# A change to a kernel

A Trainium2 kernel in raw Bass. Each change is traced through the code before it is run; then its result is given, and at the end why.

## The inputs

From the reference program:

~~~python
D_MODEL = 2048
BATCH = 1
SEQ = 256
DEPTH = 2
D_MIX = D_MODEL
ATTN_HEAD_DIM = 64
ATTN_Q_HEADS = (D_MIX // 2) // ATTN_HEAD_DIM
ATTN_KV_HEADS = ATTN_Q_HEADS // 8
ATTN_Q_WIDTH = ATTN_Q_HEADS * ATTN_HEAD_DIM
ATTN_KV_WIDTH = ATTN_KV_HEADS * ATTN_HEAD_DIM
WINDOW = 128
ATTN_BLOCK = WINDOW
ROPE_THETA = 10000.0
HGRN_HEAD_DIM = 128
HGRN_HEADS = (D_MIX // 4) // HGRN_HEAD_DIM
HGRN_WIDTH = HGRN_HEADS * HGRN_HEAD_DIM
MLSTM_HEAD_DIM = 128
MLSTM_HEADS = (D_MIX // 4) // MLSTM_HEAD_DIM
MLSTM_WIDTH = MLSTM_HEADS * MLSTM_HEAD_DIM
MLSTM_CONV = 4
CHUNK = 64
IN_SIZES = (ATTN_Q_WIDTH, ATTN_KV_WIDTH, ATTN_KV_WIDTH,
            HGRN_WIDTH, HGRN_WIDTH, HGRN_WIDTH, HGRN_WIDTH,
            2 * MLSTM_WIDTH, MLSTM_WIDTH, MLSTM_WIDTH, MLSTM_HEADS, MLSTM_HEADS)
IN_DIM = sum(IN_SIZES)
MIX_OUT = ATTN_Q_WIDTH + HGRN_WIDTH + MLSTM_WIDTH
PEER_HEADS = 8
PEER_NKEYS = 128
PEER_EXPERTS = PEER_NKEYS * PEER_NKEYS
PEER_TOPK = 16
PEER_KEY_DIM = 256
TINY = 1e-30
def setup_inputs(seed: int = 0) -> dict:
    key = jax.random.key(seed)
    ks = jax.random.split(key, 17)
    def nrm(k, shape, scale):
        return jax.random.normal(k, shape, jnp.float32) * scale
    return {
        'x': nrm(ks[0], (BATCH, SEQ, D_MODEL), 1.0),
        'norm_mix': 1.0 + nrm(ks[1], (DEPTH, D_MODEL), 0.02),
        'w_in': nrm(ks[2], (DEPTH, D_MODEL, IN_DIM), D_MODEL ** -0.5),
        'w_out': nrm(ks[3], (DEPTH, MIX_OUT, D_MODEL), MIX_OUT ** -0.5),
        'attn_sinks': nrm(ks[4], (DEPTH, ATTN_Q_HEADS), 0.5),
        'hgrn_lb_logits': nrm(ks[5], (DEPTH, HGRN_WIDTH), 0.5),
        'hgrn_out_norm': 1.0 + nrm(ks[6], (DEPTH, HGRN_WIDTH), 0.02),
        'mlstm_conv': nrm(ks[7], (DEPTH, MLSTM_CONV, 2 * MLSTM_WIDTH), MLSTM_CONV ** -0.5),
        'mlstm_i_bias': nrm(ks[8], (DEPTH, MLSTM_HEADS), 0.1),
        'mlstm_f_bias': jnp.linspace(3.0, 6.0, MLSTM_HEADS, dtype=jnp.float32)[None, :]
                        + nrm(ks[9], (DEPTH, MLSTM_HEADS), 0.1),
        'norm_ffn': 1.0 + nrm(ks[10], (DEPTH, D_MODEL), 0.02),
        'peer_query': nrm(ks[11], (DEPTH, D_MODEL, PEER_HEADS * PEER_KEY_DIM), D_MODEL ** -0.5),
        'peer_sub_keys': nrm(ks[12], (DEPTH, 2, PEER_HEADS, PEER_NKEYS, PEER_KEY_DIM // 2),
                             (PEER_KEY_DIM // 2) ** -0.5),
        'peer_u': nrm(ks[13], (DEPTH, PEER_EXPERTS, D_MODEL), D_MODEL ** -0.5),
        'peer_v': nrm(ks[14], (DEPTH, PEER_EXPERTS, D_MODEL), PEER_TOPK ** -0.5),
        'norm_final': 1.0 + nrm(ks[15], (D_MODEL,), 0.02),
    }
def setup_inputs(seed=0):
    import zlib
    import numpy as np
    out = dict(_drawn_inputs(seed))
    spreads = {}
    factors = {'attn_sinks': 4.618,
     'hgrn_out_norm': 3.004,
     'mlstm_i_bias': 22.761,
     'norm_final': 7.534,
     'norm_ffn': 2.808}
    for name, (base, spread) in spreads.items():
        noise = np.random.default_rng([zlib.crc32(name.encode()), seed]).standard_normal(out[name].shape)
        drawn = base * np.exp(spread * noise) if base else spread * noise
        out[name] = jnp.asarray(drawn.astype(out[name].dtype))
    for name, factor in factors.items():
        out[name] = (out[name] * factor).astype(out[name].dtype)
    return out
~~~

## The kernel

This version passes the check below. Parts that the changes do not touch are left out, as marked.

~~~python
from contextlib import ExitStack
import numpy as np
import concourse.bass as bass
from concourse import mybir
ALU = mybir.AluOpType
ACT = mybir.ActivationFunctionType
F32 = mybir.dt.float32
F32R = mybir.dt.float32r
U32 = mybir.dt.uint32
I32 = mybir.dt.int32
AX_X = mybir.AxisListType.X
P = 128
SEQ, D, DEPTH = 256, 2048, 2
NB = SEQ // P
NC = D // P
# ... lines 16 to 19 left out
HEADS, NKEYS, TOPK = 8, 128, 16
EXPERTS = NKEYS * NKEYS
FLOOR = 2.0 ** -60
COLS = dict(qa=0, ka=1024, va=1152, qh=1280, fh=1792, ih=2304, gh=2816, qkm=3328, vm=4352, om=4864, gates=5376)
# ... lines 24 to 33 left out
QPIECES = HEADS // 2 * QP
# ... lines 35 to 41 left out
RING = 4
VECTOR_ROWS = TOPK // 2
U_ROWS = GROUPS * TOPK + VECTOR_ROWS
V_ROWS = GROUPS * TOPK - VECTOR_ROWS
U_TURNS, V_TURNS = U_ROWS // RING - 1, V_ROWS // RING
# ... lines 47 to 49 left out
for _name, _n in (("ident", P), ("causal", P), ("levels", NL * P), ("window", 2 * P), ("cos", NB * 32),
                  ("sin", NB * 32), ("pick", NH * P), ("iota", TOPK)):
# ... lines 52 to 54 left out
def constants():
# ... lines 56 to 74 left out
    put("iota", np.arange(TOPK)[None, :])
    return c
class Signal:
    def __init__(self, sem, per_layer, start=0):
        self.sem, self.per_layer, self.start = sem, per_layer, start
    def upto(self, layer, n):
        return layer * self.per_layer + (n + self.start)
def trunk(nc, x, norm_mix, w_in, w_out, attn_sinks, hgrn_lb_logits, hgrn_out_norm, mlstm_conv, mlstm_i_bias,
          mlstm_f_bias, norm_ffn, peer_query, peer_sub_keys, peer_u, peer_v, norm_final, consts, out):
    with ExitStack() as ctx:
        def sb(name, shape, dt=F32):
            return ctx.enter_context(nc.sbuf_tensor(name, shape, dt))
        def signal(name, per_layer, start=0):
            return Signal(ctx.enter_context(nc.semaphore(name)), per_layer, start)
# ... lines 89 to 95 left out
        keysT = sb("keysT", [P, 2 * HEADS, NKEYS])
        gain = sb("gain", [P, D])
        work = sb("work", [P, 4 * NC * 256])
        PS = ctx.enter_context(nc.psum_tensor("PS", [P, 8, 512], F32))
        ones = sb("ones", [P, P])
        diag = sb("diag", [P, RING, P])
# ... lines 102 to 114 left out
        rstd = sb("rstd", [P, NB])
# ... lines 116 to 124 left out
        layer_base = sb("layer_base", [P, 1])
        idx_u = [sb(f"idx_u{b}", [P, TOPK], U32) for b in range(NB)]
# ... lines 127 to 130 left out
        tops = sb("tops", [P, TOPK])
        gsum = sb("gsum", [P, 2])
        def const(name):
            a, b = CONST[name]
            return cst[:, a:b]
        ident = const("ident")
# ... lines 137 to 151 left out
        hgain = keysT[:, 0:4, :].rearrange("p a n -> p (a n)").unsqueeze(1)
# ... lines 153 to 167 left out
        urow = [region(i * D, D) for i in range(RING)]
        vrow = [region((RING + i) * D, D) for i in range(RING)]
# ... lines 170 to 173 left out
        first_raw = region(RING * D, QP * D).rearrange("p (c n) -> p c n", c=NC)
# ... lines 175 to 178 left out
        topif = tk[:, 64:96].rearrange("p (s k) -> p s k", s=2)
        sel = tk[:, 96:112].bitcast(U32)
        selhl = tk[:, 112:144].bitcast(U32).rearrange("p (s k) -> p s k", s=2)
        selhlf = tk[:, 144:176].rearrange("p (s k) -> p s k", s=2)
        selidx = tk[:, 176:208].rearrange("p (s k) -> p s k", s=2)
        idxf = tk[:, 208:224]
        texp = tk[:, 224:240]
        left = tk[:, 240:496].rearrange("p (s n) -> p s n", s=2)
        cand = tk[:, 496:752]
        cand2 = tk[:, 752:1008]
        hot = tk[:, 1008:1520].rearrange("p (s k j) -> p s k j", s=2, k=TOPK)
        def u_turn(l, g, k):
            first = g == 0 and k < RING
            return (l * U_TURNS + g * (TOPK // RING) + k // RING + (1 if first else 0)) * 16
# ... lines 193 to 207 left out
        def bank(i, n=1):
# ... lines 209 to 229 left out
        sumsq_ready = signal("sumsq_ready", 3, start=1)
        var_ready = signal("var_ready", 3, start=1)
        std_ready = signal("std_ready", 3, start=1)
# ... lines 233 to 286 left out
        first_turned = signal("first_turned", NB)
        first_taken = signal("first_taken", NB)
        first_keyed = signal("first_keyed", NB)
        keys_turned = signal("keys_turned", 4)
        keys_taken = signal("keys_taken", 4)
        query_done = signal("query_done", QPIECES, start=1)
        query_taken = signal("query_taken", QTAKES)
        keyed = signal("keyed", HEADS - 1, start=1)
# ... lines 295 to 300 stand in the diff
        second_u_loaded = [signal(f"second_u_loaded{i}", 16) for i in range(RING)]
        v_loaded = [signal(f"v_loaded{i}", V_TURNS * 16) for i in range(RING)]
        u_free = signal("u_free", U_ROWS, start=RING)
        v_free = signal("v_free", V_ROWS, start=RING)
        dotted = signal("dotted", GROUPS)
        gelued = signal("gelued", GROUPS)
        act_ready = signal("act_ready", GROUPS)
        diag_ready = signal("diag_ready", V_ROWS)
# ... lines 309 to 318 left out
        def _(sp):
# ... lines 320 to 323 left out
            for l in range(DEPTH):
                def load_piece(p):
# ... lines 326 to 333 left out
                    if j == KV:
                        g = COLS["gates"]
                        sp.dma_start(dst[:, :, m:n], src[:, :, g:g + 2 * NH]).then_inc(raw_loaded[p % RAWS].sem, 16)
                stop_until(sp, "sp", vidx_ready.sem, vidx_ready.upto(l, 0))
                sp.dma_start(gain[:].unsqueeze(1), layer_of(norm_mix, l).partition_broadcast(P)).then_inc(gain_loaded.sem, 16)
# ... lines 339 to 359 left out
                sp.dma_start(ffn_gain.unsqueeze(1), layer_of(norm_ffn, l).partition_broadcast(P)).then_inc(gain_loaded.sem, 16)
# ... lines 361 to 376 left out
            for b, n, part in ((0, 2, slice(0, D)), (1, 4, slice(0, D // 2)), (1, 6, slice(D // 2, D))):
# ... lines 378 to 381 left out
        def _(pe):
            for s in (pieces_used, query_done, keyed):
# ... lines 384 to 391 left out
            def turn_mix(l, f):
                g, b = mix_tile(f)
                if l > 0 and f == 0:
                    pe.wait_ge(top_taken.sem, top_taken.upto(l, 0))
# ... lines 396 to 399 left out
            def products(dst, left, right, first, last):
                for i, (a, b) in enumerate(((0, 0), (0, 1), (1, 0))):
                    mm = pe.matmul(dst, left[a], right[b], start=(first and i == 0), stop=(last and i == 2))
                return mm
            def project(l, p):
# ... lines 405 to 410 left out
                for i in range(QC):
                    c = QC * q + i
                    first, last = c == 0, c == NC - 1
                    if name in ("fh", "qh", "qkm0", "qkm1"):
                        d = dst.rearrange("p b (m t) -> p (b m) t", m=2)
                        for m in range(4):
                            mm = products(d[:, m, :], [x[:, i, m * P:(m + 1) * P] for x in w], [x[:, c, :] for x in h],
                                          first and m % 2 == 0, last and m % 2 == 1)
                    else:
                        for b in range(NB):
                            mm = products(dst[:, b, 0:n], [x[:, c, b * P:(b + 1) * P] for x in h], [x[:, i, :] for x in w], first, last)
                mm.then_inc(pieces_used.sem, 1)
            for l in range(DEPTH):
# ... lines 424 to 428 left out
                def level(i):
                    if i == NL:
                        pe.wait_ge(level_taken.sem, level_taken.upto(l, NL))
                        d = bank(4, 2).rearrange("p (b h t) -> p b h t", h=NH, b=NB)
                        for h in range(NH):
                            for b in range(NB):
                                r = slice(b * P, (b + 1) * P)
# ... lines 436 to 473 left out
                def scores(n):
# ... lines 475 to 482 left out
                    for i in range(nh):
                        h = h0 + i
                        r = slice(DH * (h % 2), DH * (h % 2) + DH)
# ... lines 486 to 631 left out
                            mm = pe.matmul(PS[:, 2 + b, 0:256], ht[x][:, c, b * P:(b + 1) * P], first_w[c // (NC // 2)][y][:, c % (NC // 2), :],
                                           start=(c == 0 and (x, y) == (0, 0)), stop=(c == NC - 1 and (x, y) == (1, 0)))
                    return mm
                def turn_first(b):
                    pe.wait_ge(first_natural.sem, first_natural.upto(l, b + 1))
                    for s in range(2):
                        t = pe.transpose(PS[:, 6, s * SEQ + b * P:s * SEQ + (b + 1) * P],
                                         qp_odd[:, (2 * b + s) * P:(2 * b + s + 1) * P], ident)
                    t.then_inc(first_turned.sem, 1)
                def key_first(b):
                    pe.wait_ge(first_taken.sem, first_taken.upto(l, b + 1))
                    if b == 0:
                        pe.wait_ge(top_taken.sem, top_taken.upto(l, 0))
                    for s in range(2):
                        mm = pe.matmul(PS[:, 5, (2 * b + s) * P:(2 * b + s + 1) * P], qpT[0][:, s * SEQ + b * P:s * SEQ + (b + 1) * P],
                                       keysT[:, s * HEADS, :], start=True, stop=True)
                    mm.then_inc(first_keyed.sem, 1)
                def query_odd(s):
                    pe.wait_ge(wq_lo_ready.sem, wq_lo_ready.upto(l, 3 + s))
                    for i in range(NC // 2):
                        c = NC // 2 * s + i
                        for m in range(2):
                            mm = products(q_out[:, 2 + m, :], [x[:, i, m * P:(m + 1) * P] for x in first_w[s]], [x[:, c, :] for x in ht],
                                          c == 0 and m == 0, c == NC - 1 and m == 1)
                    mm.then_inc(query_done.sem, 1)
                def query(i, q):
# ... lines 658 to 664 left out
                    mm.then_inc(query_done.sem, 1)
                def key_scores(h, r, takes):
                    pe.wait_ge(query_taken.sem, query_taken.upto(l, takes))
                    pe.wait_ge(top_taken.sem, top_taken.upto(l, h * NB))
# ... lines 669 to 674 left out
                def sum_rows(h, b, k, last=False):
# ... lines 676 to 680 left out
                    pe.wait_ge(v_loaded[n % RING].sem, (l * V_TURNS + g * (TOPK // RING) + n // RING) * 16 + 16)
                    for j in range(4):
                        mm = pe.matmul(PS[:, j, :], diag[:, n % RING, :], vrow[n % RING][:, j * 512:(j + 1) * 512],
# ... lines 684 to 703 left out
                first_block(1, range(2, NC // 2), every).then_inc(query_done.sem, 1)
                pe.wait_ge(turned_dve.sem, turned_dve.upto(l, 16 + NB * NO))
                first_block(1, range(NC // 2, NC), every).then_inc(query_done.sem, 1)
# ... lines 707 to 736 left out
        def _(act):
# ... lines 738 to 744 left out
            def round_piece(l, p):
# ... lines 746 to 748 left out
                elif p == 0:
                    act.wait_ge(query_done.sem, query_done.upto(l, 0))
# ... lines 751 to 757 left out
            act.activation(hn[:, 0, :], xs[:, 0, :], ACT.Square, accum_out=ss[:, 0:1]).then_inc(sumsq_ready.sem, 1)
            act.wait_ge(var_ready.sem, 1)
            act.activation(rms[:], ss[:], ACT.Sqrt).then_inc(std_ready.sem, 1)
            round_piece(0, 0)
            take_mix(0, range(8))
            for l in range(DEPTH):
# ... lines 764 to 768 left out
                def drain(j):
                    round_to(4 * j + 6)
                    act.wait_ge(pieces_used.sem, pieces_used.upto(l, 4 * (j + 1)))
                    name = SLABS[j][0]
                    p = pair(j)
                    pt = p.rearrange("p b (m t) -> p (b m) t", m=2)
                    if name == "fh":
                        act.activation(cum, pt, ACT.Sigmoid)
                        a = act.activation(kk, pt, ACT.Sigmoid, scale=-1.0)
                    elif name == "qh":
                        a = act.activation(silq, pt, ACT.Silu)
                    elif name in ("qa0", "qa1"):
                        c = 512 * int(name[2])
                        a = act.activation(qraw[:, :, c:c + 512], p, ACT.Copy)
                    elif name == "kv":
                        act.activation(gnat[:], p[:, :, 256:256 + 2 * NH], ACT.Copy)
                        a = act.activation(kvraw, p[:, :, 0:256], ACT.Copy)
                    elif name in ("qkm0", "qkm1"):
                        m = 4 * int(name[3])
                        a = act.activation(cin[:, m:m + 4, :], pt, ACT.Copy)
                    elif name == "ih":
                        a = act.activation(vh, p, ACT.Copy)
                    elif name == "vm":
                        a = act.activation(vaug[:, :, :, 0:P], p.rearrange("p b (h n) -> p b h n", h=NH), ACT.Copy)
                    elif name == "gh":
                        a = act.activation(gsilu, p, ACT.Silu)
                    else:
                        a = act.activation(om_sig, p, ACT.Sigmoid)
                    a.then_inc(drained.sem, 1)
# ... lines 798 to 890 left out
                def round_first(j):
                    r, s = j // 2, j % 2
                    if r == 0:
                        for q in range(2 * s, 2 * s + 2):
                            act.wait_ge(first_loaded[q].sem, first_loaded[q].upto(l, 16))
                        act.wait_ge(pieces_used.sem, pieces_used.upto(l, PIECES - 2 + s))
                    else:
                        act.wait_ge(query_done.sem, query_done.upto(l, j - 1))
                    act.activation(hi[s][:].rearrange("p (c n) -> p c n", c=NC // 2).bitcast(F32R),
                                   first_raw[:, s * NC // 2:(s + 1) * NC // 2, 256 * r:256 * (r + 1)], ACT.Copy).then_inc(wq_hi_ready.sem, 1)
                def round_query(i, q):
                    act.wait_ge(wq_loaded.sem, wq_loaded.upto(l, 16 * (QP * i + q + 1)))
                    act.wait_ge(query_done.sem, query_done.upto(l, QP * i + QP + q - 1))
# ... lines 904 to 919 left out
                def take_natural(b):
                    act.activation(qp_odd[:, b * SEQ:(b + 1) * SEQ], PS[:, 2 + b, 0:SEQ], ACT.Copy).then_inc(first_natural.sem, 1)
                def take_first(b):
                    act.wait_ge(first_turned.sem, first_turned.upto(l, b + 1))
                    q, t = (x.rearrange("p (s t) -> p s t", s=2)[:, :, b * P:(b + 1) * P] for x in (qpT[0], bank(6)))
                    act.activation(q, t, ACT.Copy).then_inc(first_taken.sem, 1)
# ... lines 926 to 932 left out
                round_first(0)
                take_slab(2)
                round_first(1)
                act.wait_ge(pieces_used.sem, pieces_used.upto(l, PIECES))
                take_block(NO - 1, 0)
                act.wait_ge(last_taken.sem, last_taken.upto(l, 1))
                square_block(NO - 1, 0)
                act.wait_ge(first_done.sem, first_done.upto(l, 1))
                take_natural(0)
                take_block(NO - 1, 1)
                take_first(0)
# ... lines 944 to 954 stand in the diff
                def take_query(i):
                    act.wait_ge(query_done.sem, query_done.upto(l, QP * i + 2 * QP))
                    act.activation(qpT[0], bank(6), ACT.Copy)
                    act.activation(qpT[1], bank(7), ACT.Copy).then_inc(query_taken.sem, 1)
                def gate_exp(h, b):
                    act.wait_ge(tops_ready.sem, l * GROUPS + h * NB + b + 1)
                    act.activation(texp, tops[:], ACT.Exp, bias=gsum[:, 0:1], scale=rstd[:, b:b + 1], accum_out=gsum[:, 1:2]).then_inc(gate_exped.sem, 1)
                def gelu(h, b):
                    act.wait_ge(dotted.sem, l * GROUPS + h * NB + b + 1)
                    act.activation(act_k[:, b, :], pre[:, b, :], ACT.Gelu, scale=rstd[:, b:b + 1]).then_inc(gelued.sem, 1)
                def diagonals(h, b, ks, last=False):
                    g = h * NB + b
                    if ks[0] == 0:
                        act.wait_ge(act_ready.sem, l * GROUPS + g + 1)
                    for k in ks:
                        n = k // 2 if last else k
                        act.wait_ge(v_free.sem, v_free.upto(l, g * TOPK + n - RING + 1))
                        act.activation(diag[:, n % RING, :], ident, ACT.Copy, scale=act_k[:, b, k:k + 1]).then_inc(diag_ready.sem, 1)
                def act_head(h, r, i=None):
# ... lines 974 to 984 left out
                    if i is not None and r == 0:
                        round_query(i, 1)
                    diagonals(h, 1, range(2, 8))
                    gate_exp(h + 1, 1)
                    diagonals(h, 1, range(8, 12))
                    if i is not None and r == 0:
                        round_query(i, 2)
# ... lines 992 to 998 stand in the diff
                with act.Fori(0, HEADS // 2 - 1) as i:
                    for r in range(2):
                        act_head(2 * i + r, r, i)
                act_head(HEADS - 2, 0)
                diagonals(HEADS - 1, 0, range(8))
                if l + 1 < DEPTH:
                    round_piece(l + 1, 0)
# ... lines 1006 to 1010 left out
                act.activation(hn[:, 0, :], xs[:, 0, :], ACT.Square, accum_out=ss[:, 0:1]).then_inc(sumsq_ready.sem, 1)
                act.wait_ge(var_ready.sem, var_ready.upto(l, 2))
                act.activation(rms[:, 0:1], ss[:, 0:1], ACT.Sqrt).then_inc(std_ready.sem, 1)
# ... lines 1014 to 1016 left out
                for o in range(NO):
                    cols = slice(o * 512, (o + 1) * 512)
                    act.wait_ge(x1_final.sem, x1_final.upto(l, o + 1))
                    a = act.activation(hn[:, 1, cols], xs[:, 1, cols], ACT.Square, accum_out=ssq[:, 1, o:o + 1])
                a.then_inc(sumsq_ready.sem, 1)
                act.wait_ge(var_ready.sem, var_ready.upto(l, 3))
                act.activation(rms[:, 1:2], ss[:, 1:2], ACT.Sqrt).then_inc(std_ready.sem, 1)
# ... lines 1024 to 1027 left out
        def _(pool):
            tables = {"u": peer_u.rearrange("l e d -> (l e) d"), "v": peer_v.rearrange("l e d -> (l e) d")}
            for l in range(DEPTH):
                def row(table, idx, dst, free, count, loaded):
                    stop_until(pool, "pool", free.sem, free.upto(l, count))
                    pool.indirect_dma_start(out=dst, out_offset=None, in_=tables[table],
                                            in_offset=bass.IndirectOffsetOnAxis(ap=idx, axis=0)).then_inc(loaded.sem, 16)
                def fetch_u(h, b, k):
                    g = h * NB + b
                    if k == 0:
                        pool.wait_ge(idx_ready.sem, idx_ready.upto(l, g + 1))
                    row("u", idx_u[b][:, k:k + 1], urow[k % RING], u_free, g * TOPK + k - RING + 1, u_loaded[k % RING])
                def fetch_v(h, b, k):
                    g = h * NB + b
                    if k == 0:
                        pool.wait_ge(vidx_ready.sem, vidx_ready.upto(l, g + 1))
                    row("v", idx_v[b][:, k:k + 1], vrow[k % RING], v_free, g * TOPK + k - RING + 1, v_loaded[k % RING])
                def fetch_last(k):
                    n, i = k // 2, k // 2 % RING
                    if k == 0:
                        pool.wait_ge(vidx_ready.sem, vidx_ready.upto(l, GROUPS))
                    if k % 2 == 0:
# ... lines 1050 to 1060 stand in the diff
                for k in range(RING):
                    row("v", idx_v[0][:, k:k + 1], vrow[k], u_free, RING + k + 1, v_loaded[k])
                for k in range(3 * RING, TOPK):
                    fetch_u(0, 0, k)
                for k in range(TOPK):
                    fetch_u(0, 1, k)
                    if k >= RING:
                        fetch_v(0, 0, k)
                with pool.Fori(0, HEADS - 1) as h:
                    for k in range(TOPK):
                        fetch_u(h + 1, 0, k)
                        fetch_v(h, 1, k)
                    for k in range(TOPK):
                        fetch_u(h + 1, 1, k)
# ... lines 1075 to 1078 left out
        def _(dve):
            def bc(ap, shape):
                return ap.to_broadcast(shape)
            for s in (u_free, v_free, gain_used, wq_lo_ready, small_used, top_taken, vidx_ready, sum_taken):
                dve.sem_inc(s.sem, s.start)
            dve.memset(ones[:], 1.0)
            dve.memset(layer_base[:], 0.0)
# ... lines 1086 to 1097 left out
            dve.tensor_tensor(lbt[:, 0, :], z[:, 0, :], z[:, 1, :], ALU.add)
# ... lines 1099 to 1101 left out
            for i in range(DEPTH):
                dve.tensor_tensor(lbt[:, 2 + i, :], z[:, i, :], lbt[:, 1, :], ALU.mult)
            dve.drain()
            dve.tensor_tensor(lbt[:, 0, :], lbt[:, 2, :], lbt[:, 3, :], ALU.add)
# ... lines 1106 to 1109 left out
            dve.tensor_scalar(lb_all[:, 1], z, -1.0, 1.0, ALU.mult, ALU.add)
            dve.drain()
            def variance(b, stage):
                dve.wait_ge(sumsq_ready.sem, stage)
                if b is not None and b == 1:
                    dve.tensor_reduce(ss[:, 1:2], ssq[:, 1:2, :], AX_X, ALU.add)
                    dve.drain()
                cols = slice(0, NB) if b is None else slice(b, b + 1)
                dve.tensor_scalar(ss[:, cols], ss[:, cols], 1.0 / D, EPS, ALU.mult, ALU.add).then_inc(var_ready.sem, 1)
            def invert(b, stage):
                cols = slice(0, NB) if b is None else slice(b, b + 1)
                dve.wait_ge(std_ready.sem, stage)
                dve.reciprocal(rstd[:, cols], rms[:, cols])
                dve.drain()
            def normalise(l, b):
                dve.wait_ge(gain_loaded.sem, gain_loaded.upto(l, 16))
                n = D // 2 if b == 0 else 512
                for a in range(0, D, n):
                    dve.scalar_tensor_tensor(out=hn[:, b, a:a + n], in0=xs[:, b, a:a + n], scalar=rstd[:, b:b + 1], in1=gain[:, a:a + n],
                                             op0=ALU.mult, op1=ALU.mult).then_inc(normed.sem, 1)
# ... lines 1130 to 1146 left out
            dve.tensor_tensor_reduce(hn[:, 1, :], xs[:, 1, :], xs[:, 1, :], 1.0, 0.0, ALU.mult, ALU.add, ss[:, 1:2])
            dve.drain()
            variance(None, 1)
            invert(None, 1)
# ... lines 1151 to 1155 left out
            for l in range(DEPTH):
# ... lines 1157 to 1165 left out
                dve.tensor_scalar(sinks8[:], sinks[:, 0, :], DH ** 0.5, None, ALU.mult)
# ... lines 1167 to 1173 left out
                dve.tensor_tensor(kk, kk, bc(lb[:, 1, :].unsqueeze(2), [P, NH, SEQ]), ALU.mult)
                for h in range(NH):
                    dve.tensor_scalar(cum[:, h, :], cum[:, h, :], lb[:, 1, h:h + 1], lb[:, 0, h:h + 1], ALU.mult, ALU.add)
# ... lines 1177 to 1184 left out
                dve.tensor_tensor(cum, cum, wts[0], ALU.add)
                dve.drain()
                for h in range(NH):
                    for b in range(NB):
                        r = cum[:, h, b * P:(b + 1) * P]
                        dve.tensor_tensor_scan(r, ones[:], r, 0.0, ALU.mult, ALU.add)
# ... lines 1191 to 1194 left out
                def difference(i):
                    w = wts[i % 2]
                    if i < NL:
                        L = LEVELS[i]
                        (cl, cr), (wl, wr) = halves(cum, L), halves(w, L)
                        m = bc(cl[:, :, L - 1:L], [P, NH * SEQ // (2 * L), L])
                        dve.tensor_tensor(wl, m, cl, ALU.subtract)
                        d = dve.tensor_tensor(wr, cr, m, ALU.subtract)
                    else:
                        d = dve.tensor_tensor(w[:, :, 0:P], bc(cum[:, :, P - 1:P], [P, NH, P]), cum[:, :, 0:P], ALU.subtract)
                    d.then_inc(level_diff.sem, 1)
                def weigh(i):
# ... lines 1207 to 1213 left out
                    else:
                        right, left = ([a[:, :, t] for a in (o, x, w)]
                                       for o, x, t in ((qa_w, silq, slice(P, SEQ)), (kk_w, kk, slice(0, P))))
                    dve.tensor_tensor(*right, ALU.mult)
                    dve.tensor_tensor(*left, ALU.mult).then_inc(level_ops.sem, 1)
                def take_level(i):
                    stop_until(dve, "dve", level_scored.sem, level_scored.upto(l, i + 1))
                    o = hsc[:, 0:2].rearrange("p b h t -> p (b h t)")
                    if i < NL:
# ... lines 1223 to 1225 left out
                        m = m.bitcast(I32).unsqueeze(1).to_broadcast([P, NB * NH, n, L])
                        o = o.rearrange("p (x g u) -> p x g u", x=NB * NH, u=2 * L)[:, :, :, L:2 * L]
                        d = PS[:, 4 + i % 2, :].rearrange("p (x g u) -> p x g u", x=NB * NH, u=L)
                    else:
                        m = ident.bitcast(I32).unsqueeze(1).to_broadcast([P, NB * NH, P])
# ... lines 1231 to 1241 left out
                for i in range(NL + 1):
# ... lines 1243 to 1248 left out
                    if i == NL - 1:
                        dve.wait_ge(drained.sem, drained.upto(l, 3))
                        dve.tensor_tensor(gnat[:], gnat[:], bc(gate_bias[:], [P, NB, 2 * NH]), ALU.add).then_inc(gates_nat.sem, 1)
                take_level(NL)
                split_to(LEVEL_STEP[NL] + 3)
                cs = [const(n).rearrange("p (b f) -> p b f", b=NB).unsqueeze(2) for n in ("cos", "sin")]
                def rotate(x1, x2, r1, r2, n, tmp, pieces=0):
                    cos, sin = (bc(c, [P, NB, n, 32]) for c in cs)
                    dve.tensor_tensor(r1, x1, cos, ALU.mult)
                    dve.tensor_tensor(tmp, x2, sin, ALU.mult)
                    dve.tensor_tensor(r2, x2, cos, ALU.mult)
# ... lines 1260 to 1263 left out
                    dve.tensor_tensor(tmp, x1, sin, ALU.mult)
                    dve.drain()
                    dve.tensor_tensor(r2, r2, tmp, ALU.add)
# ... lines 1267 to 1275 left out
                dve.tensor_tensor_scan(R[5], ones[0:NH, 0:1].to_broadcast([NH, SEQ]), R[1], 0.0, ALU.mult, ALU.add)
# ... lines 1277 to 1281 left out
                dve.scalar_tensor_tensor(out=R[4], in0=R[5], scalar=-1.0, in1=R[3], op0=ALU.mult, op1=ALU.subtract)
# ... lines 1283 to 1292 left out
                for i in range(2):
                    split_to(22 + i)
                    dve.wait_ge(drained.sem, drained.upto(l, 4 + i))
                    hs = slice(8 * i, 8 * i + 8)
# ... lines 1297 to 1304 left out
                def soft(n):
                    b, h0, nh = BATCHES[n]
                    hs = slice(h0, h0 + nh)
# ... lines 1308 to 1311 left out
                    m = const("window")[:, 0:2 * P] if b == 1 else const("window")[:, P:2 * P]
                    pr = probs.rearrange("p (h s) -> p h s", h=nh)
                    for r in range(2):
                        dve.tensor_tensor(pr.rearrange("p (j r) s -> p r j s", r=2)[:, r],
                                          PS[:, 6 + r, :].rearrange("p (j s) -> p j s", j=nh // 2),
                                          bc(m.unsqueeze(1), [P, nh // 2, (b + 1) * P]), ALU.add)
                    dve.drain()
                    dve.tensor_reduce(mx[:, b, hs], pr, AX_X, ALU.max)
# ... lines 1320 to 1322 left out
                    dve.tensor_scalar(nmx[:, b, hs], mx[:, b, hs], -DH ** -0.5, None, ALU.mult)
                    dve.drain()
                    dve.tensor_tensor(esink[:, b, hs], nmx[:, b, hs], sinks[:, 0, hs], ALU.add)
                    dve.drain().then_inc(masked.sem, 1)
                def take_probs(n):
                    b, h0, nh = BATCHES[n]
                    hs = slice(h0, h0 + nh)
                    split_to(27 + 2 * n)
                    dve.wait_ge(exped.sem, exped.upto(l, n + 1))
                    dve.tensor_tensor(rinv[:, b, hs], rowsum[:, b, hs], esink[:, b, hs], ALU.add)
# ... lines 1333 to 1336 left out
                    dve.tensor_tensor(pr, pr, bc(rinv[:, b, hs].unsqueeze(2), [P, nh, (b + 1) * P]), ALU.mult
# ... lines 1338 to 1343 left out
                def convolve(i):
# ... lines 1345 to 1348 left out
                    for j in range(CONV):
                        s = CONV - 1 - j
                        for m in tiles:
                            w = conv_w[:, j, m:m + 1]
                            if j == 0:
                                dve.tensor_scalar(cout[:, m, s:], cin[:, m, 0:SEQ - s], w, None, ALU.mult)
                            else:
                                dve.scalar_tensor_tensor(out=cout[:, m, s:], in0=cin[:, m, 0:SEQ - s], scalar=w,
                                                         in1=cout[:, m, s:], op0=ALU.mult, op1=ALU.add)
# ... lines 1358 to 1378 left out
                for a in (0, SEQ):
                    dve.tensor_tensor(mw[:, :, a:a + P], mw[:, :, a:a + P], bc(const("causal").unsqueeze(1), [P, NH, P]), ALU.mult)
                dve.drain()
                for i in range(2):
# ... lines 1383 to 1385 left out
                    for j in range(2):
                        dve.scalar_tensor_tensor(out=mp[:, 2 * i + j, :], in0=PS[:, base + j, 0:SEQ + P], scalar=P ** -0.5,
                                                 in1=mw[:, 2 * i + j, :], op0=ALU.mult, op1=ALU.mult)
# ... lines 1389 to 1394 left out
                dve.scalar_tensor_tensor(out=dn, in0=dn, scalar=-1.0, in1=dn, op0=ALU.mult, op1=ALU.max)
# ... lines 1396 to 1401 left out
                for b in range(NB):
                    dve.tensor_tensor(ym[:, b, :].rearrange("p (k i n) -> p k i n", k=2, i=2), weighted[:, 2 * b:2 * b + 2, :, 0:P],
                                      bc(den[:, b, :].rearrange("p (k i) -> p k i", i=2).unsqueeze(3), [P, 2, 2, P]), ALU.mult)
# ... lines 1405 to 1407 left out
                dve.tensor_tensor(gsilu, gsilu, bc(hgain, [P, NB, 512]), ALU.mult)
                split_to(44)
                dve.wait_ge(hgrn_sq.sem, hgrn_sq.upto(l, 1))
                dve.tensor_reduce(hss[:], osq, AX_X, ALU.add)
                dve.drain()
                dve.tensor_scalar(hss[:], hss[:], 1.0 / P, EPS, ALU.mult, ALU.add).then_inc(hgrn_var.sem, 1)
# ... lines 1414 to 1427 left out
                dve.tensor_tensor(yh.rearrange("p b (h n) -> p b h n", h=NH), PS[:, 4:6, :].rearrange("p b (h n) -> p b h n", h=NH),
                                  bc(hss[:].unsqueeze(3), [P, NB, NH, P]), ALU.mult)
                dve.drain()
                dve.tensor_tensor(yh, yh, gsilu, ALU.mult)
# ... lines 1432 to 1436 left out
                dve.tensor_tensor(ym, ym, om_sig, ALU.mult)
# ... lines 1438 to 1453 left out
                def take_out(o):
                    cols = slice(o * 512, (o + 1) * 512)
                    dve.wait_ge(pieces_used.sem, pieces_used.upto(l, 4 * (NS + o + 1)))
                    dve.tensor_tensor(xs[:, :, cols], xs[:, :, cols], pair(NS + o), ALU.add).then_inc(out_taken.sem, 1)
                    dve.drain()
                    dve.wait_ge(gain_loaded.sem, gain_loaded.upto(l, 32))
                    dve.tensor_tensor(hn[:, :, cols], xs[:, :, cols], bc(ffn_gain[:, cols].unsqueeze(1), [P, NB, 512]),
                                      ALU.mult).then_inc(slab_ready.sem, 1)
                def take_last(b):
                    cols = slice((NO - 1) * 512, D)
                    dve.tensor_tensor(xs[:, b, cols], xs[:, b, cols], pair(NS + NO - 1)[:, b, :], ALU.add).then_inc(last_taken.sem, 1)
                    dve.drain()
                    dve.tensor_tensor(hn[:, b, cols], xs[:, b, cols], ffn_gain[:, cols], ALU.mult).then_inc(last_ready.sem, 1)
# ... lines 1467 to 1489 left out
                def mean_square():
                    dve.wait_ge(sumsq_ready.sem, sumsq_ready.upto(l, 1))
                    dve.tensor_reduce(ss[:], ssq[:], AX_X, ALU.add)
                    dve.drain()
                    dve.tensor_scalar(ss[:], ss[:], 1.0 / D, EPS, ALU.mult, ALU.add).then_inc(var_ready.sem, 1)
                def top16(vals, idx, src, spare):
                    dve.max(vals[:, 0:8], src)
                    dve.drain()
                    dve.max_index(idx[:, 0:8], vals[:, 0:8], src)
                    dve.match_replace(spare, vals[:, 0:8], src, -3.0e38)
# ... lines 1500 to 1502 left out
                    dve.max_index(idx[:, 8:16], vals[:, 8:16], spare)
# ... lines 1504 to 1506 left out
                def choose_first(h, b, first=False):
                    if first:
                        dve.wait_ge(first_keyed.sem, first_keyed.upto(l, b + 1))
                    elif b == 0:
                        dve.wait_ge(keyed.sem, keyed.upto(l, h))
                    top_keys(b, 0)
                def choose_second(h, b):
                    top_keys(b, 1)
                    dve.drain().then_inc(top_taken.sem, 1)
                    dve.tensor_tensor(cand.rearrange("p (i j) -> p i j", i=TOPK), bc(topv[:, 0, :].unsqueeze(2), k3),
# ... lines 1517 to 1529 stand in the diff
                    dve.tensor_scalar(selhl[:, 1, :], sel, 15, None, ALU.bitwise_and)
                    dve.drain()
                    dve.tensor_copy(selhlf, selhl)
                    dve.drain()
                    for s in range(2):
                        dve.tensor_tensor(hot[:, s], bc(selhlf[:, s, :].unsqueeze(2), k3),
                                          bc(const("iota").unsqueeze(1), k3), ALU.is_equal)
                    dve.drain()
                    for s in range(2):
                        dve.tensor_tensor(hot[:, s], hot[:, s], bc(topif[:, s, :].unsqueeze(1), k3), ALU.mult)
                    dve.drain()
                def choose_rows(h, b):
                    dve.tensor_reduce(selidx, hot, AX_X, ALU.add)
                    dve.drain()
                    dve.scalar_tensor_tensor(out=idxf, in0=selidx[:, 0, :], scalar=float(NKEYS), in1=selidx[:, 1, :],
                                             op0=ALU.mult, op1=ALU.add)
# ... lines 1546 to 1562 stand in the diff
                    g = h * NB + b
                    for k in ks:
                        if g == 0 and RING <= k < 2 * RING:
                            dve.wait_ge(second_u_loaded[k % RING].sem, second_u_loaded[k % RING].upto(l, 16))
                            r = vrow[k % RING]
                        else:
                            dve.wait_ge(u_loaded[k % RING].sem, u_turn(l, g, k))
                            r = urow[k % RING]
                        dve.tensor_tensor_reduce(r, r, hn[:, b, :], 1.0, 0.0, ALU.mult, ALU.add, pre[:, b, k:k + 1]
                                                 ).then_inc(u_free.sem, 1)
                def dots_between(h, b, k, hc, bc_, *first):
                    dots(h, b, [k])
                    choose_first(hc, bc_, *first)
# ... lines 1576 to 1582 stand in the diff
                    choose_rows(hc, bc_)
                def activate(h, b):
                    dve.drain().then_inc(dotted.sem, 1)
                    dve.wait_ge(gelued.sem, l * GROUPS + h * NB + b + 1)
                    dve.tensor_tensor(act_k[:, b, :], act_k[:, b, :], gate[:, b, :], ALU.mult).then_inc(act_ready.sem, 1)
                def take_sum(h, b):
                    dve.wait_ge(v_free.sem, v_free.upto(l, (h * NB + b + 1) * TOPK))
                    dve.tensor_tensor(xs[:, b, :], xs[:, b, :], bank(0, 4), ALU.add)
                    return dve.drain().then_inc(sum_taken.sem, 1)
                def take_last_sum():
                    dve.wait_ge(v_free.sem, v_free.upto(l, V_ROWS))
                    for o in range(NO):
                        r = xs[:, NB - 1, o * 512:(o + 1) * 512]
                        dve.tensor_tensor(r, r, bank(o), ALU.add).then_inc(x1_final.sem, 1)
                    dve.drain().then_inc(sum_taken.sem, 1)
                def add_row(n):
                    dve.wait_ge(u_loaded[n % RING].sem, u_turn(l, GROUPS, n))
                    r = xs[:, NB - 1, :]
                    dve.scalar_tensor_tensor(out=r, in0=urow[n % RING], scalar=act_k[:, NB - 1, 2 * n + 1:2 * n + 2], in1=r,
                                             op0=ALU.mult, op1=ALU.add)
                    dve.drain().then_inc(u_free.sem, 1)
                def dve_head(h, r, i=None):
                    dots(h, 1, range(0, 2))
                    if i is not None:
                        split_query(i, 3 * r)
                    dots(h, 1, range(2, 7))
                    dots_between(h, 1, 7, h + 1, 0)
                    v_indices(h, 1)
                    dots(h, 1, range(12, TOPK))
                    activate(h, 1)
                    take_sum(h, 0)
                    dots(h + 1, 0, range(0, 2))
                    if i is not None and r == 0:
                        split_query(i, 1)
                    dots(h + 1, 0, range(2, 5))
                    dots_between(h + 1, 0, 5, h + 1, 1)
                    v_indices(h + 1, 0)
                    dots(h + 1, 0, range(10, 13))
                    if i is not None and r == 0:
                        split_query(i, 2)
# ... lines 1623 to 1634 stand in the diff
                        dve_head(2 * i + r, r, i)
                dve_head(HEADS - 2, 0)
                v_indices(HEADS - 1, 1)
                dots(HEADS - 1, 1, range(8))
                if l + 1 < DEPTH:
                    split_piece(l + 1, 0)
                dots(HEADS - 1, 1, range(8, TOPK))
                activate(HEADS - 1, 1)
                take_sum(HEADS - 1, 0)
                dve.drain().then_inc(x0_final.sem, 1)
                dve.tensor_scalar(layer_base[:], layer_base[:], float(EXPERTS), None, ALU.add)
                add_row(0)
                add_row(1)
                variance(0, sumsq_ready.upto(l, 2))
                add_row(2)
                invert(0, std_ready.upto(l, 2))
# ... lines 1651 to 1663 left out
                variance(1, sumsq_ready.upto(l, 3))
                invert(1, std_ready.upto(l, 3))
# ... lines 1666 to 1687 left out
~~~

## The check

Each version is built for the chip and then run in the instruction-level simulator with its race detector on. The run must end, and the outputs must be finite and agree with the reference within bounds. A version can fail by a data race, a semaphore race, a deadlock, NaN or inf, wrong values, a read of memory that it has not written, or a refusal by the build. The simulator fills memory that was never written with NaN and refuses most reads of bytes that still belong to an earlier tile.

## Change 1, to the kernel above

~~~diff
--- before.py
+++ after.py
@@ -295,6 +295,7 @@
         top_taken = signal("top_taken", GROUPS, start=1)
         tops_ready = signal("tops_ready", GROUPS)
         gate_exped = signal("gate_exped", GROUPS)
+        eight_ready = signal("eight_ready", 1)
         idx_ready = signal("idx_ready", GROUPS)
         vidx_ready = signal("vidx_ready", GROUPS, start=1)
         u_loaded = [signal(f"u_loaded{i}", U_TURNS * 16) for i in range(RING)]
@@ -944,11 +945,12 @@
                 act.wait_ge(last_taken.sem, last_taken.upto(l, 2))
                 square_block(NO - 1, 1).then_inc(sumsq_ready.sem, 1)
                 round_first(2)
+                act.wait_ge(query_done.sem, query_done.upto(l, 2))
+                take_natural(1)
+                round_first(3)
+                take_first(1)
                 act.wait_ge(var_ready.sem, var_ready.upto(l, 1))
                 act.activation(rms[:], ss[:], ACT.Sqrt).then_inc(std_ready.sem, 1)
-                act.wait_ge(query_done.sem, query_done.upto(l, 2))
-                take_natural(1)
-                take_first(1)
                 def take_odd():
                     act.wait_ge(query_done.sem, query_done.upto(l, 4))
                     act.activation(qpT[1], bank(7), ACT.Copy).then_inc(query_taken.sem, 1)
@@ -992,7 +994,6 @@
                     diagonals(h, 1, range(12, TOPK))
                     gelu(h + 1, 0)
                 gate_exp(0, 0)
-                round_first(3)
                 take_odd()
                 gate_exp(0, 1)
                 gelu(0, 0)
@@ -1050,11 +1051,13 @@
                         row("v", idx_v[NB - 1][:, k:k + 1], vrow[i], v_free, LAST_V + n - RING + 1, v_loaded[i])
                     else:
                         row("v", idx_v[NB - 1][:, k:k + 1], urow[i], u_free, GROUPS * TOPK + n - RING + 1, u_loaded[i])
+                pool.wait_ge(eight_ready.sem, eight_ready.upto(l, 1))
                 for k in range(RING):
-                    fetch_u(0, 0, k)
+                    row("u", idx_u[0][:, k:k + 1], urow[k], u_free, k - RING + 1, u_loaded[k])
                 stop_until(pool, "pool", wq_lo_ready.sem, wq_lo_ready.upto(l, QP))
                 for k in range(RING, 2 * RING):
                     row("u", idx_u[0][:, k:k + 1], vrow[k % RING], v_free, k - 2 * RING + 1, second_u_loaded[k % RING])
+                pool.wait_ge(idx_ready.sem, idx_ready.upto(l, 1))
                 for k in range(2 * RING, 3 * RING):
                     row("u", idx_u[0][:, k:k + 1], urow[k % RING], u_free, k - 2 * RING + 1, u_loaded[k % RING])
                 pool.wait_ge(vidx_ready.sem, vidx_ready.upto(l, 1))
@@ -1517,13 +1520,9 @@
                                       bc(topv[:, 1, :].unsqueeze(1), k3), ALU.add)
                     dve.tensor_copy(topif, topi)
                     dve.drain()
-                def choose_pairs(h, b, first=False):
-                    if first and b == 0:
-                        mean_square()
+                def choose_pairs(h, b):
                     top16(tops[:], sel, cand, cand2)
                     dve.drain()
-                    if first and b == 0:
-                        invert(None, std_ready.upto(l, 1))
                     dve.tensor_scalar(gsum[:, 0:1], tops[:, 0:1], rstd[:, b:b + 1], -1.0, ALU.mult, ALU.mult).then_inc(tops_ready.sem, 1)
                 def choose_halves(h, b):
                     dve.tensor_scalar(selhl[:, 0, :], sel, 4, None, ALU.logical_shift_right)
@@ -1546,17 +1545,54 @@
                     dve.drain()
                     dve.tensor_scalar(idx_u[b][:], idxf, layer_base[:, 0:1], None, ALU.add)
                     dve.drain().then_inc(idx_ready.sem, 1)
+                    gates(h, b)
+                def eight(n):
+                    ks = slice(8 * n, 8 * n + 8)
+                    k8 = [P, 8, TOPK]
+                    dve.tensor_scalar(selhl[:, 0, ks], sel[:, ks], 4, None, ALU.logical_shift_right)
+                    dve.tensor_scalar(selhl[:, 1, ks], sel[:, ks], 15, None, ALU.bitwise_and)
+                    dve.drain()
+                    dve.tensor_copy(selhlf[:, :, ks], selhl[:, :, ks])
+                    dve.drain()
+                    for s in range(2):
+                        dve.tensor_tensor(hot[:, s, ks], bc(selhlf[:, s, ks].unsqueeze(2), k8),
+                                          bc(const("iota").unsqueeze(1), k8), ALU.is_equal)
+                    dve.drain()
+                    for s in range(2):
+                        dve.tensor_tensor(hot[:, s, ks], hot[:, s, ks], bc(topif[:, s, :].unsqueeze(1), k8), ALU.mult)
+                    dve.drain()
+                    dve.tensor_reduce(selidx[:, :, ks], hot[:, :, ks], AX_X, ALU.add)
+                    dve.drain()
+                    dve.scalar_tensor_tensor(out=idxf[:, ks], in0=selidx[:, 0, ks], scalar=float(NKEYS), in1=selidx[:, 1, ks],
+                                             op0=ALU.mult, op1=ALU.add)
+                    dve.drain()
+                    dve.tensor_scalar(idx_u[0][:, ks], idxf[:, ks], layer_base[:, 0:1], None, ALU.add)
+                    return dve.drain()
+                def gates(h, b):
                     dve.wait_ge(gate_exped.sem, l * GROUPS + h * NB + b + 1)
                     dve.reciprocal(gsum[:, 1:2], gsum[:, 1:2])
                     dve.drain()
                     dve.tensor_scalar(gate[:, b, :], texp, gsum[:, 1:2], None, ALU.mult)
                     dve.drain()
-                def choose(h, b, first=False):
-                    choose_first(h, b, first)
-                    choose_second(h, b)
-                    choose_pairs(h, b, first)
-                    choose_halves(h, b)
-                    choose_rows(h, b)
+                def choose_early():
+                    choose_first(0, 0, True)
+                    choose_second(0, 0)
+                    dve.max(tops[:, 0:8], cand)
+                    dve.drain()
+                    dve.max_index(sel[:, 0:8], tops[:, 0:8], cand)
+                    dve.drain()
+                    dve.wait_ge(sumsq_ready.sem, sumsq_ready.upto(l, 1))
+                    eight(0).then_inc(eight_ready.sem, 1)
+                    dve.match_replace(cand2, tops[:, 0:8], cand, -3.0e38)
+                    dve.drain()
+                    dve.max(tops[:, 8:16], cand2)
+                    dve.drain()
+                    dve.max_index(sel[:, 8:16], tops[:, 8:16], cand2)
+                    dve.drain()
+                    eight(1).then_inc(idx_ready.sem, 1)
+                    mean_square()
+                    invert(None, std_ready.upto(l, 1))
+                    dve.tensor_scalar(gsum[:, 0:1], tops[:, 0:1], rstd[:, 0:1], -1.0, ALU.mult, ALU.mult).then_inc(tops_ready.sem, 1)
                 def v_indices(h, b):
                     dve.tensor_copy(idx_v[b][:], idx_u[b][:]).then_inc(vidx_ready.sem, 1)
                 def dots(h, b, ks):
@@ -1576,7 +1612,7 @@
                     dots(h, b, [k + 1])
                     choose_second(hc, bc_)
                     dots(h, b, [k + 2])
-                    choose_pairs(hc, bc_, *first)
+                    choose_pairs(hc, bc_)
                     dots(h, b, [k + 3])
                     choose_halves(hc, bc_)
                     dots(h, b, [k + 4])
@@ -1623,12 +1659,14 @@
                     dots(h + 1, 0, range(13, TOPK))
                     activate(h + 1, 0)
                     take_sum(h, 1)
-                choose(0, 0, first=True)
+                choose_early()
                 v_indices(0, 0)
                 split_first(2)
+                gates(0, 0)
+                dots(0, 0, [0])
                 split_first(3)
-                dots_between(0, 0, 0, 0, 1, True)
-                dots(0, 0, range(5, TOPK))
+                dots_between(0, 0, 1, 0, 1, True)
+                dots(0, 0, range(6, TOPK))
                 activate(0, 0)
                 for i in range(HEADS // 2 - 1):
                     for r in range(2):
~~~

### Trace

1. The hunks, in order.
- H1: new semaphore `eight_ready`, one increment a layer.
- H2 (act): the Sqrt into `rms` and its `var_ready` wait move behind `take_natural(1)`, `round_first(3)`, `take_first(1)`. Touches `hi[1]`, `first_raw`, `qp_odd`, `qpT[0]`, PS banks 3 and 6.
- H3 (act): `round_first(3)` leaves its place after `gate_exp(0, 0)`.
- H4 (pool): u fetches k = 0..7 wait on `eight_ready`; the `idx_ready` wait moves before k = 8.
- H5 (dve): `choose_pairs` loses `mean_square` and `invert`.
- H6 (dve): new `eight(n)`, `gates`, `choose_early`; touches `sel`, `selhl`, `selhlf`, `hot`, `selidx`, `idxf`, `idx_u[0]`, `tops`, `cand2`, `gsum`, `gate`.
- H7: `choose_pairs` called without `first`.
- H8 (dve): new order `choose_early`, `v_indices`, `split_first(2)`, `gates(0, 0)`, dot 0, `split_first(3)`, dots 1..5, dots 6..15.

2. Counts per layer. `eight_ready`: one increment, pool waits for l+1 (1, then 2). `idx_ready`: `eight(1)` gives increment 1, `choose_rows` the other 15; 16 = GROUPS (8 heads × 2 blocks). `tops_ready`: one in `choose_early`, 15 in `choose_pairs`. `gates`: (0,0) called directly, waiting `gate_exped` ≥ 16l+1; the other 15 from `choose_rows`. `wq_hi_ready`: four `round_first` calls, still in order 0..3. Dots of group 0: [0], then `dots_between` with k = 1 covers 1..5, then 6..15; 16 increments of `u_free` in rising k. No wait value has shifted.

3. `round_first(3)` moved forward. j = 3 gives r = 1, s = 1; it writes `hi[1]` after `act.wait_ge(query_done.sem, query_done.upto(l, j - 1))`, that is upto(l, 2). Is the last PE reader of `hi[1]` done? Increment 2 is `first_block(1, range(NC // 2, NC), every).then_inc(query_done.sem, 1)`, chunks 8..15, the ones held in `first_w[1]`. The Trainium skill, "TensorE: Matmul & The Clock Gate", states that matmuls start and finish in program order, so block 0's reads of that half are complete too. The wait travels inside the function, so the move keeps it. The vector reader of the old `hi[1]` is `split_first(1)`, whose body is left out. The loads `first_loaded[2]`, `[3]` were awaited in `round_first(1)`, earlier on act.

4. Does the later Sqrt close a cycle? The vector engine now stops at `invert(None, std_ready.upto(l, 1))` inside `choose_early`, before `split_first(2)`. Act must pass three waits to reach the Sqrt.
- `query_done` upto(l, 2): needs `first_block(1, ...)` and `turned_dve`. In the old order act waited for this before `gate_exp(0, 0)`, and the vector engine waited for `gate_exped` in `choose_rows(0, 0)` before `split_first(2)`. So PE reaches it without `split_first(2)`.
- `first_turned` upto(l, 2) in `take_first(1)`: `turn_first(1)` needs `first_natural` 2 from `take_natural(1)`, issued just before. It also stood before `gate_exp(0, 0)`, so it cannot lie behind `query_odd(0)`, which waits `wq_lo_ready` upto(l, 3) from `split_first(2)`.
- `var_ready` upto(l, 1): from `mean_square()`, after `eight(1)`; the vector engine needs only `first_keyed` 1 and `sumsq_ready` upto(l, 1) before it, and act gives `take_first(0)` and `square_block(NO - 1, 1)` ahead of the moved block.
Could PE need `rstd` work first? PE's `top_taken` increment comes from `choose_second(0, 0)`, before `invert`. Every link runs forward.

5. After the Sqrt. Act runs `gate_exp(0, 0)` on `tops_ready` 16l+1, the last line of `choose_early`; then `take_odd` waits `query_done` upto(l, 4), needing `split_first(3)`. The vector path to it: `gates(0, 0)` needs `gate_exped`, already given; `dots(0, 0, [0])` needs `u_loaded[0]` ≥ `u_turn(l, 0, 0)` = (l·U_TURNS + 1)·16, which is 16 in layer 0. Pool fetches row 0 after `eight_ready` and `u_free` upto(l, −3) = 1 with start 4, unchanged from `fetch_u(0, 0, 0)`. Row 0 precedes the pool's `wq_lo_ready` upto(l, QP) stop, so dot 0 does not depend on `split_first(3)`. Dots 1..3 use rows also fetched before the stop; dot 4 follows `split_first(3)`, which releases the second batch. Row k = 8 waits `u_free` upto(l, 1), given by dot 0.

6. Earlier write of `urow[0..3]`. The removed `idx_ready` wait carried, through `mean_square`, the `sumsq_ready` ordering. Could the gathers now overwrite a region of `work` that act or PE still reads? `choose_early` keeps `dve.wait_ge(sumsq_ready.sem, sumsq_ready.upto(l, 1))` before `eight(0).then_inc(eight_ready.sem, 1)`, so all act work up to `square_block(NO - 1, 1)` precedes the gathers. Lost is only the Sqrt, which touches `ss` and `rms`; `round_first(2)`, issued before it, writes `hi[0]` and reads `first_raw`. `first_raw` is `region(RING * D, QP * D)`, elements from 8192 up, while `urow` covers 0..8191. The vrow fetches that overwrite `first_raw` still stop on `wq_lo_ready` upto(l, QP). The placement of `hi`, `qp_odd` and the other aliases is left out.

7. `idx_u[0]` split in halves. `eight(0)` writes columns 0..7 and increments on its final drain; pool reads columns 0..7 for k = 0..7 after that. `eight(1)` writes columns 8..15, disjoint from gathers in flight; k = 8..15 follow `pool.wait_ge(idx_ready.sem, idx_ready.upto(l, 1))`. `fetch_u(0, 1, 0)` waits upto(l, 2). The next write of `idx_u[0]` is `choose_rows(1, 0)`, after all sixteen dots of group 0 have waited on their loads. `v_indices(0, 0)` copies all 16 columns after `eight(1)`'s drain. `layer_base` is raised at the previous layer's end, many drains earlier.

8. Inside `eight(n)`. `hot[:, s, ks]` is [128, 8, 16], matching `k8`; `hot[:, :, ks]` is [128, 2, 8, 16], reduced along X into `selidx[:, :, ks]` [128, 2, 8]. All operands are SBUF, start at partition 0, and keep the dtypes of `choose_halves` and `choose_rows`. The Trainium skill, "VectorE: DVE Perf Modes", warns that a same-engine read after write needs explicit ordering; here a `dve.drain()` stands between every producer and consumer. `topif` is drained in `choose_second`. `match_replace(cand2, tops[:, 0:8], cand, ...)` reads `cand`, which `eight(0)` does not touch (`hot` begins at 1008, `cand` spans 496..751). The second `max` and `max_index` read `cand2` after drains. The selected indices equal those of `top16`.

9. `tops`, `gsum`, `texp`, `rstd`. `invert` ends on a drain before `gsum[:, 0:1]` reads `rstd[:, 0:1]`. `gates(0, 0)` waits for act's Exp, then reads `texp` and `gsum[:, 1:2]` and drains, all before `choose_pairs(0, 1)` rewrites `tops` and increments `tops_ready` 2, which releases `gate_exp(0, 1)`. `gelu(0, 0)` reads `rstd` behind `dotted`, after `invert`. `mean_square` writes `ss`; act reads it behind `var_ready`. In layer 1 the write of `tops` follows the last `gates` wait of layer 0. Each pair has an ordering line.

10. Weighing. Counts match, no cycle appears, and the new vector code is drained at each hand-over. The riskiest new access is the early gather into `urow[0..3]`, closed by the `sumsq_ready` wait placed before the `eight_ready` increment together with the `u_free` stop; second is `round_first(3)` writing `hi[1]`, closed by its `query_done` upto(l, 2) wait. The residual risk is a race through aliases in omitted lines. The version is expected to pass.

Verdict before the run: it passes the check (chance of passing: 77 in 100).

### Result

The version failed with a data race.

~~~text
PsumBankConflict: PSUM bank conflict (core 0): PE WRITE(PS) and the earlier DVE READ(PS) both use PSUM bank 5, partitions 0-31, and nothing orders them: the earlier instruction is DVE instruction #346 and engine PE is only synchronized with DVE instructions through #338.
Prior Instruction I-12270 : DVE MatchReplace out=[dt.float32@gain_set+880:[[2048, 128], [1, 128]]] in=[dt.float32@gain_set+528:[[2048, 128], [1, 8]], dt.float32@PS_set+2688:[[4096, 128], [1, 128]]] imm_value=-3e+38 
Current Instruction I-3012 :  PE Matmult wait:S[first_taken]>=2 out=[dt.float32@PS_set+2816:[[4096, 128], [1, 128]]] in=[dt.float32@keysT_set:[[2048, 128], [1, 128]], dt.float32@gain_set+128:[[2048, 128], [1, 128]]] start_tensor_calc=True stop_tensor_calc=True tile_size=(128, 128) tile_position=(0, 0) 
~~~

## Trying a fix

PE offset 2816 is 5·512 + 256: `key_first(1)`, s = 0, in layer 0 (`first_taken` ≥ 2). DVE offset 2688 is 5·512 + 128: `MatchReplace` on block 0's second key scores, likely inside `top_keys(0, 1)`. Disjoint columns still share bank 5. `key_first(1)` waits only for `take_first(1)`. Before change 1, that function followed act's `var_ready` wait, which `mean_square` satisfied after `choose_second(0, 0)`; H2 moved it ahead of that wait, so the indirect ordering is gone. A repair can make PE wait until DVE has left bank 5. `top_taken` upto(l, 1), incremented on the drain after `top_keys(0, 1)`, says exactly that. Placing the wait in `key_first` keeps act's new order; `key_scores` already waits on `top_taken` itself.

~~~diff
--- before.py
+++ after.py
@@ -642,6 +642,5 @@
                 def key_first(b):
                     pe.wait_ge(first_taken.sem, first_taken.upto(l, b + 1))
-                    if b == 0:
-                        pe.wait_ge(top_taken.sem, top_taken.upto(l, 0))
+                    pe.wait_ge(top_taken.sem, top_taken.upto(l, b))
                     for s in range(2):
                         mm = pe.matmul(PS[:, 5, (2 * b + s) * P:(2 * b + s + 1) * P], qpT[0][:, s * SEQ + b * P:s * SEQ + (b + 1) * P],
~~~

Block 0 keeps its threshold of 16l + 1; block 1 waits for 16l + 2, given by `choose_second(0, 0)`, which needs only `first_keyed` 1 from the earlier `key_first(0)`. The old chain imposed that order indirectly, so no cycle appears. The next `top_taken` increment needs `first_keyed` 2 and follows the new wait. What remains is a hidden alias race: `eight_ready` no longer implies `query_done` upto(l, 1), and the layout of `work` is partly left out. Chance of passing: 84 in 100.

The patched version passed the check.

The run confirms that nothing else in the check fails once `key_first(1)` waits for `top_taken` upto(l, 1); the patched version was not run on a chip. It is a cure: it replaces the lost order at the line that needs it, and holds block 1's matmuls, with what PE issues after them, until the vector engine has read block 0's scores out of bank 5. Act keeps its new order. Placing the read in `top_keys(0, 1)` guesses at a left-out body. The try's sentence that `eight_ready` no longer implies `query_done` upto(l, 1) is not shown either: `eight_ready` follows `first_keyed` 1, and whether PE issues `key_first(0)` before or after that `query_done` increment stands in left-out lines.

## Why change 1 failed

The rule comes from the message and from the Trainium skill, "PSUM — Partial Sum Buffer": two engines must not touch one bank × quadrant at once, even on disjoint columns. By that page an overlap on a chip raises `PSUM_COLLISION` and the reader mostly gets wrong data (not run).

Before the change, `first_taken` 2 implied through act's `var_ready` wait that the drain in `choose_second(0, 0)` had passed.

The trace in hindsight. Step 4 visited `take_first(1)` only for deadlock and closed with "Every link runs forward." No step asked what the `var_ready` wait had ordered for the lines that jumped ahead of it. Step 4 also speaks of "PE's `top_taken` increment"; the increment is the vector engine's, in `choose_second`, and PE only waits on it. Step 1 listed "PS banks 3 and 6" and stopped at act's own operands, without following the `first_taken` increment to its waiter.

The printed code showed most of it: `key_first` writes bank 5 for both blocks, waits on `top_taken` only `if b == 0`, and `choose_first` starts `top_keys` on `first_keyed` 1, while block 1's matmuls are still to come. The body of `top_keys` is left out, so the vector read of bank 5 is seen only in the message.

Step 6's "Lost is only the Sqrt" is too narrow, since `round_first(2)`, whose operands the step does go on to name, also left the gathers' ordering; the patched version keeps that and the simulator did not object. Step 10 ranked the `urow` gather and `hi[1]` as the main risks and missed bank 5.

To carry over. When instructions move ahead of a wait on their engine, follow each semaphore they increment to its waiter and check what that waiter had inherited from the skipped wait. For PSUM, compare by bank × quadrant, not by columns.
